# A change to a kernel

A Trainium2 kernel in Tile for eight cores. Each change is traced through the code before it is run; then its result is given, and at the end why.

## The inputs

From the reference program:

~~~python
D_MODEL = 1024
BATCH = 1
SEQ = 512
DEPTH = 1
DEC_BATCH = 1
DEC_SEQ = 1024
PAST_LEN = 128
CONV_W = D_MODEL // 2
POOL_W = D_MODEL // 2
N_POOL_GROUPS = 4
POOL_GC = POOL_W // N_POOL_GROUPS
POOL_WINDOWS = (2, 4, 8, 16)
KERNEL_SIZE = 31
IN_COLS = 2 * CONV_W + POOL_W
N_EXPERTS = 16
CAPACITY_FACTOR = 2
D_EXPERT = 2 * D_MODEL
PLE_DIM = 256
EPS = 1e-6
kernel_name = "hybrid_conv_pool_ec_encoder"
_drawn_inputs = setup_float32
def setup_float32(seed: int = 0) -> dict:
    key = jax.random.key(0)
    ks = jax.random.split(key, 24)
    f = jnp.float32
    nrm = lambda k, shape, scale: jax.random.normal(k, shape, f) * scale
    return {
        "x_prompt": nrm(ks[0], (BATCH, SEQ, D_MODEL), 1.0),
        "x_sample": nrm(ks[1], (DEC_BATCH, DEC_SEQ, D_MODEL), 1.0),
        "p_prompt": nrm(ks[2], (DEPTH, BATCH, SEQ, PLE_DIM), 1.0),
        "p_sample": nrm(ks[3], (DEPTH, DEC_BATCH, DEC_SEQ, PLE_DIM), 1.0),
        "norm1_g": 1.0 + nrm(ks[4], (DEPTH, D_MODEL), 0.02),
        "w_in": nrm(ks[5], (DEPTH, D_MODEL, IN_COLS), D_MODEL ** -0.5),
        "conv_k": nrm(ks[6], (DEPTH, KERNEL_SIZE, 1, CONV_W), KERNEL_SIZE ** -0.5),
        "conv_b": nrm(ks[7], (DEPTH, CONV_W), 0.02),
        "conv_ln_g": 1.0 + nrm(ks[8], (DEPTH, CONV_W), 0.02),
        "conv_ln_b": nrm(ks[9], (DEPTH, CONV_W), 0.02),
        "pool_w": nrm(ks[10], (DEPTH, N_POOL_GROUPS, POOL_GC, POOL_GC), POOL_GC ** -0.5),
        "pool_scale": 1.0 + nrm(ks[11], (DEPTH, N_POOL_GROUPS, POOL_GC), 0.1),
        "w_out": nrm(ks[12], (DEPTH, D_MODEL, D_MODEL), D_MODEL ** -0.5),
        "norm2_g": 1.0 + nrm(ks[13], (DEPTH, D_MODEL), 0.02),
        "w_router": nrm(ks[14], (DEPTH, D_MODEL, N_EXPERTS), D_MODEL ** -0.5),
        "w_gate": nrm(ks[15], (DEPTH, N_EXPERTS, D_MODEL, D_EXPERT), D_MODEL ** -0.5),
        "w_up": nrm(ks[16], (DEPTH, N_EXPERTS, D_MODEL, D_EXPERT), D_MODEL ** -0.5),
        "w_down": nrm(ks[17], (DEPTH, N_EXPERTS, D_EXPERT, D_MODEL), D_EXPERT ** -0.5),
        "w_ple": nrm(ks[18], (DEPTH, PLE_DIM, D_MODEL), PLE_DIM ** -0.5),
        "w_pg": nrm(ks[19], (DEPTH, D_MODEL, D_MODEL), D_MODEL ** -0.5),
        "b_pg": nrm(ks[20], (DEPTH, D_MODEL), 0.02),
        "final_g": 1.0 + nrm(ks[21], (D_MODEL,), 0.02),
    }
def setup_float32(seed=0):
    import zlib
    import numpy as np
    out = dict(_drawn_inputs(seed))
    spreads = {}
    factors = {'norm1_g': 3.583,
     'conv_b': 3.83,
     'conv_ln_g': 5.438,
     'conv_ln_b': 6.709,
     'norm2_g': 4.704,
     'b_pg': 200.0,
     'final_g': 20.769}
    for name, (base, spread) in spreads.items():
        noise = np.random.default_rng([zlib.crc32(name.encode()), seed]).standard_normal(out[name].shape)
        drawn = base * np.exp(spread * noise) if base else spread * noise
        out[name] = __import__('jax').numpy.asarray(drawn.astype(out[name].dtype))
    for name, factor in factors.items():
        out[name] = (out[name] * factor).astype(out[name].dtype)
    return out
def setup_inputs():
    return {k: jnp.asarray(v).astype(jnp.bfloat16) for k, v in setup_float32(0).items()}
~~~

## The kernel

This version passes the check below.

~~~python
import numpy as np
import concourse.bass as bass
import concourse.tile as tile
from concourse import mybir
F32, BF16, F16 = mybir.dt.float32, mybir.dt.bfloat16, mybir.dt.float16
ACT = mybir.ActivationFunctionType
ALU = mybir.AluOpType
AX = mybir.AxisListType
GROUP = [list(range(8))]
EPS = 1e-6
RING = 13
def input_shard_spec():
    c8 = ("core_a", "core_b", "hbm")
    return {
        "p_prompt": (None, None, c8, None),
        "p_sample": (None, None, c8, None),
        "w_gate": (None, c8, None, None),
        "w_up": (None, c8, None, None),
        "w_down": (None, c8, None, None),
    }
def _tables():
    a = np.arange(128)
    ct = np.zeros((128, 784), np.float32)
    ct[:, 0:128] = np.eye(128)
    ct[:, 128:256] = a[None, :]
    ct[:, 256:384] = a[:, None] >= a[None, :]
    for q in range(4):
        ct[:, 384 + q * 64:384 + (q + 1) * 64] = (16 * q + a[:, None] % 16) == np.arange(64)[None, :]
    ct[:, 768:770] = a[:, None] % 2 == np.arange(2)[None, :]
    ct[:, 640:768] = ct[:, 256:384].reshape(128, 2, 4, 16).transpose(0, 2, 1, 3).reshape(128, 128)
    mask = np.ones((8, 128), np.float32)
    mask[0, 0:32] = 0
    mask[7, 96:128] = 0
    icnt = np.zeros((8, 4, 192), np.float32)
    for r in range(8):
        for g, w in enumerate((2, 4, 8, 16)):
            for base, n, L in ((0, 64, 512), (64, 128, 1024)):
                t = np.arange(n) + r * n
                lo = np.maximum(t - w // 2, 0)
                hi = np.minimum(t + w // 2 - 1, L - 1)
                icnt[r, g, base:base + n] = 1.0 / (hi - lo + 1)
    return ct, mask.reshape(8, 128, 1), icnt.reshape(8, 768)
def run(g):
    for _ in g:
        pass
def adv(g, n):
    for _ in range(n):
        next(g, None)
def mix(main, side, every, first=0):
    n = -first
    for _ in main:
        n += 1
        if n >= every:
            n = 0
            next(side, None)
        yield
    run(side)
class Seq:
    def __init__(self, name, n):
        self.s, self.n, self.nx, self.L, self.cap = name, n, n + 32, 8 * n, n
        self.nt = self.L // 128
def kernel(tc, ins, outs):
    nc = tc.nc
    ve, sc, gp, pe = nc.vector, nc.scalar, nc.gpsimd, nc.tensor
    ct_np, mask_np, icnt_np = _tables()
    ct_d = nc.inline_tensor(ct_np, name="ctab")
    mask_d = nc.inline_tensor(mask_np, name="masktab")
    icnt_d = nc.inline_tensor(icnt_np, name="icnttab")
    P, S = Seq("P", 64), Seq("S", 128)
    from contextlib import ExitStack
    es = ExitStack()
    cp = es.enter_context(tc.sbuf_pool(name="cp", bufs=1))
    wp = es.enter_context(tc.sbuf_pool(name="wp", bufs=RING))
    lp = es.enter_context(tc.sbuf_pool(name="lp", bufs=1))
    psm = es.enter_context(tc.psum_pool(name="psm", bufs=4))
    pst = es.enter_context(tc.psum_pool(name="pst", bufs=2))
    pss = es.enter_context(tc.psum_pool(name="pss", bufs=2))
    fs = ExitStack()
    fp = fs.enter_context(tc.sbuf_pool(name="fp", bufs=1))
    def mm_tile(shape, dtype=F32, name="mm"):
        return psm.tile(shape, dtype, name=name, tag="mm")
    def tr_tile(shape, dtype=F32, name="tr"):
        return pst.tile(shape, dtype, name=name, tag="tr")
    def sm_tile(shape, dtype=F32, name="sm"):
        return pss.tile(shape, dtype, name=name, tag="sm")
    def wtile(dtype=BF16):
        return wp.tile([128, 8192 // mybir.dt.size(dtype)], dtype, name="w", tag="w")
    pid = nc.sync.partition_id()
    pida = nc.scalar.partition_id()
    xs, xp = ins["x_sample"], ins["x_prompt"]
    xB = fp.tile([128, 1024], BF16, name="xB")
    xA = fp.tile([128, 1024], BF16, name="xA")
    prv, nxt = (pid + 7) & 7, (pid + 1) & 7
    prva = (pida + 7) & 7
    nc.sync.dma_start(out=xB[32:96, :], in_=xp[0, bass.ds(pid * 64, 64), :])
    nc.scalar.dma_start(out=xB[16:32, :], in_=xp[0, bass.ds(prva * 64 + 48, 16), :])
    nc.sync.dma_start(out=xB[96:112, :], in_=xp[0, bass.ds(nxt * 64, 16), :])
    nc.scalar.dma_start(out=xB[0:16, :], in_=xs[0, bass.ds(prva * 128 + 112, 16), :])
    nc.sync.dma_start(out=xB[112:128, :], in_=xs[0, bass.ds(nxt * 128, 16), :])
    kck = fp.tile([31, 512], BF16, name="kck", tag="kck")
    nc.gpsimd.dma_start(out=kck[:], in_=ins["conv_k"][0, :, 0, :])
    g1b = fp.tile([128, 1024], BF16, name="g1b", tag="g1b")
    nc.gpsimd.dma_start(out=g1b[:], in_=ins["norm1_g"][0:1, :].to_broadcast([128, 1024]))
    mask = cp.tile([128, 1], F32, name="mask")
    ct = cp.tile([128, 784], F32, name="ct")
    nc.sync.dma_start(out=ct[:, 0:128], in_=ct_d[:, 0:128])
    hTu = wtile(F16)
    nc.scalar.dma_start(out=mask[:], in_=mask_d[bass.ds(pida, 1), :, :].rearrange("a p f -> (a p) f"))
    nc.scalar.dma_start(out=xA[:], in_=xs[0, bass.ds(pida * 128, 128), :])
    def load_w(src, pat_k):
        t = wtile()
        v = t[:].rearrange("p (k f) -> p k f", k=pat_k)
        nc.sync.dma_start(out=v, in_=src.rearrange("(k p) f -> p k f", p=128))
        return v
    w_in = {}
    for j in (2, 0, 1):
        w_in[j] = load_w(ins["w_in"][0, :, j * 512:(j + 1) * 512], 8)
    nc.sync.dma_start(out=ct[:, 128:784], in_=ct_d[:, 128:784])
    vin = fp.tile([24, 128], BF16, name="vin")
    nc.sync.dma_start(out=vin[0:4, :], in_=ins["conv_b"][0].rearrange("(a b) -> a b", b=128))
    nc.sync.dma_start(out=vin[4:8, :], in_=ins["conv_ln_g"][0].rearrange("(a b) -> a b", b=128))
    nc.sync.dma_start(out=vin[8:12, :], in_=ins["conv_ln_b"][0].rearrange("(a b) -> a b", b=128))
    nc.sync.dma_start(out=vin[12:16, :], in_=ins["pool_scale"][0])
    nc.sync.dma_start(out=vin[16:24, :], in_=ins["norm2_g"][0].rearrange("(a b) -> a b", b=128))
    icnt = fp.tile([128, 4, 192], F32, name="icnt")
    nc.sync.dma_start(out=icnt[:].rearrange("p a b -> p (a b)"), in_=icnt_d[bass.ds(pid, 1), :].to_broadcast([128, 768]))
    poolw = fp.tile([128, 4, 128], BF16, name="poolw")
    nc.sync.dma_start(out=poolw[:], in_=ins["pool_w"][0].rearrange("g c d -> c g d"))
    wr = fp.tile([128, 8, 16], BF16, name="wr")
    nc.sync.dma_start(out=wr[:], in_=ins["w_router"][0].rearrange("(k p) e -> p k e", p=128))
    w_out = [load_w(ins["w_out"][0, :, j * 512:(j + 1) * 512], 8) for j in range(2)]
    ones = cp.tile([128, 1], BF16, name="ones")
    ve.memset(ones[:], 1.0)
    mones = cp.tile([128, 1], BF16, name="mones")
    ve.memset(mones[:], -1.0)
    onerow = cp.tile([1, 128], BF16, name="onerow")
    ve.memset(onerow[:], 1.0)
    mhalf = cp.tile([128, 1], F32, name="mhalf")
    ve.memset(mhalf[:], -0.5)
    epst = cp.tile([128, 1], F32, name="epst")
    ve.memset(epst[:], EPS)
    warm = cp.tile([128, 1], F32, name="warm")
    idf = ct[:, 0:128]
    idb = cp.tile([128, 128], BF16, name="idb")
    idh = cp.tile([128, 128], F16, name="idh")
    gem = ct[:, 256:384]
    def rstd_of(src, scale, eps, n, name):
        t = lp.tile([128, 1], F32, name=name + "t")
        ve.tensor_scalar(out=t[0:n], in0=src, scalar1=scale, scalar2=eps, op0=ALU.mult, op1=ALU.add)
        r = lp.tile([128, 1], F32, name=name + "r")
        gp.tensor_tensor(out=r[0:n], in0=t[0:n], in1=mhalf[0:n], op=ALU.pow)
        return r
    for q in (P, S):
        o = 0 if q is P else 1536
        q.hT = [hTu[:, o + i * 8 * q.nx:o + (i + 1) * 8 * q.nx].rearrange("p (k t) -> p k t", k=8) for i in range(2)]
    def norm1_stat(tn, x):
        ss = lp.tile([128, 1], F32, name="ss" + tn)
        junk = fp.tile([128, 1024], BF16, name="junk", tag="t2k" if tn == "A" else "h2kb")
        sc.activation(out=junk[:], in_=x[:], func=ACT.Square, accum_out=ss[:])
        sq = lp.tile([128, 1], F32, name="sq" + tn)
        sc.activation(out=sq[:], in_=ss[:], func=ACT.Sqrt, scale=1.0 / 1024, bias=epst[:])
        return sq
    def norm1_rstd(tn, sq):
        r = lp.tile([128, 1], F32, name="r1" + tn)
        ve.reciprocal(out=r[:], in_=sq[:])
        if tn == "B":
            rm = lp.tile([128, 1], F32, name="rm")
            ve.tensor_tensor(out=rm[:], in0=r[:], in1=mask[:], op=ALU.mult)
            r = rm
        return r
    def norm1(tn, x, r):
        h = fp.tile([128, 1024], F32, name="h", tag="f4k")
        hh = fp.tile([128, 1024], F16, name="hh", tag="h2ka")
        hl = fp.tile([128, 1024], F16, name="hl", tag="h2kb")
        for c in (slice(0, 512), slice(512, 1024)):
            ve.scalar_tensor_tensor(out=h[:, c], in0=x[:, c], scalar=r[:], in1=g1b[:, c], op0=ALU.mult, op1=ALU.mult)
            sc.copy(out=hh[:, c], in_=h[:, c])
        for c in (slice(0, 512), slice(512, 1024)):
            ve.tensor_tensor(out=hl[:, c], in0=h[:, c], in1=hh[:, c], op=ALU.subtract)
        yield
        for i, src in enumerate((hh, hl)):
            for k0 in (0, 4):
                tp = tr_tile([128, 4, 128], F16)
                for k in range(4):
                    pe.transpose(tp[:, k, :], src[:, (k0 + k) * 128:(k0 + k + 1) * 128], idh[:])
                if tn == "B":
                    (sc.copy if k0 else ve.tensor_copy)(out=P.hT[i][:, k0:k0 + 4, :], in_=tp[:, :, 16:112])
                    sc.copy(out=S.hT[i][:, k0:k0 + 4, 0:16], in_=tp[:, :, 0:16])
                    ve.tensor_copy(out=S.hT[i][:, k0:k0 + 4, 144:160], in_=tp[:, :, 112:128])
                else:
                    (sc.copy if k0 else ve.tensor_copy)(out=S.hT[i][:, k0:k0 + 4, 16:144], in_=tp[:])
    EN = mybir.EngineType
    es.enter_context(tc.manual_schedule(engines={EN.PE, EN.DVE, EN.Activation}))
    sc.activation(out=warm[:], in_=epst[:], func=ACT.Sqrt)
    ve.tensor_copy(out=idb[:], in_=idf)
    ve.tensor_copy(out=idh[:], in_=idf)
    kps = sm_tile([128, 4, 32], BF16)
    for j in range(4):
        pe.transpose(kps[:, j, 0:31], kck[:, j * 128:(j + 1) * 128], idb[0:31, 0:31])
    kT = fp.tile([128, 4, 31], F32, name="kT")
    ve.tensor_scalar(out=kT[:], in0=kps[:, :, 0:31], scalar1=0.5, scalar2=None, op0=ALU.mult)
    sB = norm1_stat("B", xB)
    nB = norm1("B", xB, norm1_rstd("B", sB))
    sA = norm1_stat("A", xA)
    next(nB)
    run(nB)
    nA = norm1("A", xA, norm1_rstd("A", sA))
    next(nA)
    diag = []
    for j in range(2):
        d = wtile()[:, 0:3968].rearrange("p (k c) -> p k c", k=31)
        gp.affine_select(out=d, in_=kT[:, j, :].unsqueeze(2).to_broadcast([128, 31, 128]), pattern=[[0, 31], [1, 128]],
                         compare_op=ALU.is_equal, fill=0.0, base=0, channel_multiplier=-1)
        diag.append(d)
    def in_matmul(out, q, unit, j):
        m = 0
        for i in range(2):
            for k in range(8):
                pe.matmul(out, lhsT=w_in[unit][:, k, j * 128:(j + 1) * 128], rhs=q.hT[i][:, k, :], start=m == 0, stop=m == 15)
                m += 1
    def zpool(q):
        q.zp = fp.tile([128, 4, q.nx], F32, name="zp" + q.s)
        for g in (3, 2, 1, 0):
            zp = mm_tile([128, q.nx], name="zpp")
            in_matmul(zp[:], q, 2, g)
            sc.copy(out=q.zp[:, g, :], in_=zp[:])
            yield
    def zconv(q):
        n, nx, s = q.n, q.nx, q.s
        q.uh = fp.tile([128, 2, nx], F16, name="uh" + s)
        q.ul = fp.tile([128, 2, nx], F16, name="ul" + s)
        q.u3 = fp.tile([128, 2, nx], F32, name="u3" + s)
        for j in (2, 3, 0, 1):
            zz = mm_tile([128, 2, nx], name="zz")
            in_matmul(zz[:, 0, :], q, 0, j)
            in_matmul(zz[:, 1, :], q, 1, j)
            th = fp.tile([128, 160], F32, name="th", tag="th", bufs=2)
            sc.activation(out=th[:, 0:nx], in_=zz[:, 1, :], func=ACT.Tanh, scale=0.5)
            if j >= 2:
                u2 = q.u3[:, j - 2, :]
            else:
                u2 = fp.tile([128, 160], F32, name="u2", tag="u2", bufs=2)[:, 0:nx]
            ve.scalar_tensor_tensor(out=u2, in0=th[:, 0:nx], scalar=1.0, in1=zz[:, 0, :], op0=ALU.add, op1=ALU.mult)
            if j < 2:
                sc.copy(out=q.uh[:, j, :], in_=u2)
            yield
            if j < 2:
                ve.tensor_tensor(out=q.ul[:, j, :], in0=u2, in1=q.uh[:, j, :], op=ALU.subtract)
            yield
    def conv(q):
        n, s = q.n, q.s
        for j in range(2):
            cps = mm_tile([128, n], name="cps")
            for i, src in enumerate((q.uh, q.ul)):
                for k in range(31):
                    pe.matmul(cps[:], lhsT=diag[j][:, k, :], rhs=src[:, j, 1 + k:1 + k + n], start=(i == 0 and k == 0), stop=(i == 1 and k == 30))
                if i == 0:
                    yield
            sc.activation(out=q.c[:, j, :], in_=cps[:], func=ACT.Identity, bias=cb[:, j:j + 1])
            yield
    def taps(q):
        n = q.n
        q.c = fp.tile([128, 4, n], F32, name="c" + q.s)
        for k in range(31):
            for j in (2, 3):
                c, u = q.c[:, j, :], q.u3[:, j - 2, 1 + k:1 + k + n]
                if k == 0:
                    ve.tensor_scalar(out=c, in0=u, scalar1=kT[:, j, 0:1], scalar2=cb[:, j:j + 1], op0=ALU.mult, op1=ALU.add)
                else:
                    ve.scalar_tensor_tensor(out=c, in0=u, scalar=kT[:, j, k:k + 1], in1=c, op0=ALU.mult, op1=ALU.add)
                yield
    def pool_branch(q):
        n, nx, s = q.n, q.nx, q.s
        q.yh = fp.tile([128, 8, n], F16, name="yh" + s, tag="h2ka" if q is S else "yhP")
        q.yl = fp.tile([128, 8, n], F16, name="yl" + s, tag="h2kb" if q is S else "ylP")
        base = 0 if q is P else 64
        q.phl_ = {}
        for g in (3, 2, 1, 0):
            a = q.zp[:, g, :]
            cur, lo, hi = a, 0, nx
            for st in range(g + 1):
                left = 1 if st == 0 else 1 << (st - 1)
                right = 0 if st == 0 else 1 << (st - 1)
                nxt_t = fp.tile([128, 160], F32, name="pw", tag="pw", bufs=3)
                gp.tensor_tensor(out=nxt_t[:, lo + left:hi - right], in0=cur[:, lo:hi - right - left], in1=cur[:, lo + left + right:hi], op=ALU.add)
                cur, lo, hi = nxt_t, lo + left, hi - right
            m1 = fp.tile([128, 128], F32, name="pm1", tag="pm1", bufs=4)
            gp.tensor_tensor(out=m1[:, 0:n], in0=cur[:, 16:16 + n], in1=icnt[:, g, base:base + n], op=ALU.mult)
            gp.tensor_tensor(out=m1[:, 0:n], in0=m1[:, 0:n], in1=a[:, 16:16 + n], op=ALU.subtract)
            ph = fp.tile([128, 128], F16, name="ph", tag="ph", bufs=4)
            gp.tensor_copy(out=ph[:, 0:n], in_=m1[:, 0:n])
            pl = fp.tile([128, 128], F16, name="pl", tag="pl", bufs=4)
            gp.tensor_tensor(out=pl[:, 0:n], in0=m1[:, 0:n], in1=ph[:, 0:n], op=ALU.subtract)
            q.phl_[g] = (ph, pl)
    def pool_mm(q):
        n = q.n
        for g in (3, 2, 1, 0):
            ph, pl = q.phl_[g]
            yps = mm_tile([128, n], name="yps")
            pe.matmul(yps[:], lhsT=poolw[:, g, :], rhs=ph[:, 0:n], start=True, stop=False)
            pe.matmul(yps[:], lhsT=poolw[:, g, :], rhs=pl[:, 0:n], start=False, stop=True)
            sc.activation(out=q.yh[:, 4 + g, :], in_=yps[:], func=ACT.Copy, scale=psc[:, g:g + 1])
            ve.scalar_tensor_tensor(out=q.yl[:, 4 + g, :], in0=yps[:], scalar=psc[:, g:g + 1], in1=q.yh[:, 4 + g, :], op0=ALU.mult, op1=ALU.subtract)
    def layer_norm(q):
        n, s = q.n, q.s
        lnp = sm_tile([n, 512], F32, name="lnp" + s)
        for j in (0, 1, 2, 3):
            pe.transpose(lnp[:, j * 128:(j + 1) * 128], q.c[:, j, :], idf)
        bst = lp.tile([128, 6], F32, name="bst" + s)
        ve.bn_stats(out=bst[0:n], in_=lnp[:])
        bag = lp.tile([128, 2], F32, name="bag" + s)
        ve.bn_aggr(out=bag[0:n], in_=bst[0:n])
        r = rstd_of(bag[0:n, 1:2], 1.0, EPS, n, "ln" + s)
        yield
        cn = fp.tile([128, 512], F32, name="cn", tag="g1b")
        ve.tensor_scalar(out=cn[0:n], in0=lnp[:], scalar1=bag[0:n, 0:1], scalar2=r[0:n], op0=ALU.subtract, op1=ALU.mult)
        yield
        cnp = tr_tile([128, 4, n], F32, name="cnp")
        nr = fp.tile([128, 4, n], F32, name="nr", tag="nr")
        for j in range(4):
            pe.transpose(cnp[:, j, :], cn[0:n, j * 128:(j + 1) * 128], ct[0:n, 0:n])
        yield
        for j in range(4):
            if j % 2:
                sc.activation(out=nr[:, j, :], in_=cnp[:, j, :], func=ACT.Identity, scale=lg[:, j:j + 1], bias=lb[:, j:j + 1])
            else:
                ve.tensor_scalar(out=nr[:, j, :], in0=cnp[:, j, :], scalar1=lg[:, j:j + 1], scalar2=lb[:, j:j + 1], op0=ALU.mult, op1=ALU.add)
        t = fp.tile([128, 4, n], F32, name="nt", tag="nt")
        sc.activation(out=t[:], in_=nr[:], func=ACT.Tanh, scale=0.5)
        yield
        ve.scalar_tensor_tensor(out=t[:], in0=t[:], scalar=1.0, in1=nr[:], op0=ALU.add, op1=ALU.mult)
        sc.activation(out=q.yh[:, 0:4, :], in_=t[:], func=ACT.Copy, scale=0.5)
        yield
        ve.scalar_tensor_tensor(out=q.yl[:, 0:4, :], in0=t[:], scalar=0.5, in1=q.yh[:, 0:4, :], op0=ALU.mult, op1=ALU.subtract)
    def x1_first(q):
        n, s = q.n, q.s
        xsrc, idsl = (xB, idb[:, 32:96]) if q is P else (xA, idb[:])
        q.xps = [mm_tile([128, 4, n], name="xps") for _ in range(2)]
        for d in range(8):
            xps = q.xps[d // 4][:, d % 4, :]
            pe.matmul(xps, lhsT=xsrc[:, d * 128:(d + 1) * 128], rhs=idsl, start=d % 4 == 0, stop=False, skip_group_check=True)
        for g in (3, 2, 1, 0):
            for d in range(8):
                for src in (q.yh, q.yl):
                    pe.matmul(q.xps[d // 4][:, d % 4, :], lhsT=w_out[d // 4][:, 4 + g, (d % 4) * 128:(d % 4 + 1) * 128], rhs=src[:, 4 + g, :], start=False, stop=False, skip_group_check=True)
            yield
    def x1_router(q):
        n, s = q.n, q.s
        x1T = fp.tile([128, 8, n], F32, name="x1T" + s, tag="f4k" if q is S else "t2k")
        q.x1 = lp.tile([128, 1024], F32, name="x1" + s)
        for dg in range(2):
            for dd in range(4):
                for k in range(4):
                    for src in (q.yh, q.yl):
                        pe.matmul(q.xps[dg][:, dd, :], lhsT=w_out[dg][:, k, dd * 128:(dd + 1) * 128], rhs=src[:, k, :], start=False, stop=k == 3 and src is q.yl, skip_group_check=True)
            (sc.copy if dg else ve.tensor_copy)(out=x1T[:, dg * 4:dg * 4 + 4, :], in_=q.xps[dg][:])
        yield
        lgp = sm_tile([n, 16], F32, name="lgp")
        ss2 = lp.tile([128, 2], F32, name="ss2" + s)
        tps = []
        for dg in range(2):
            tp = tr_tile([n, 512], F32, name="x1p")
            for dd in range(4):
                pe.transpose(tp[:, dd * 128:(dd + 1) * 128], x1T[:, dg * 4 + dd, :], idf)
            for d in range(dg * 4, dg * 4 + 4):
                pe.matmul(lgp[:], lhsT=x1T[:, d, :], rhs=gw[:, d, :], start=d == 0, stop=d == 7)
            junk = fp.tile([128, 512], BF16, name="junk2", tag="kck")
            sc.activation(out=junk[0:n], in_=tp[:], func=ACT.Square, accum_out=ss2[0:n, dg:dg + 1])
            tps.append(tp)
        yield
        mx = lp.tile([128, 1], F32, name="mx" + s)
        ve.reduce_max(out=mx[0:n], in_=lgp[:], axis=AX.X)
        sst = lp.tile([128, 1], F32, name="sst" + s)
        ve.tensor_tensor(out=sst[0:n], in0=ss2[0:n, 0:1], in1=ss2[0:n, 1:2], op=ALU.add)
        r2 = rstd_of(sst[0:n], 1.0 / 1024, EPS, n, "r2" + s)
        yield
        nmx = lp.tile([128, 1], F32, name="nmx" + s)
        ve.scalar_tensor_tensor(out=nmx[0:n], in0=mx[0:n], scalar=-1.0, in1=r2[0:n], op0=ALU.mult, op1=ALU.mult)
        ex = lp.tile([128, 16], F32, name="ex" + s)
        se = lp.tile([128, 1], F32, name="se" + s)
        sc.activation(out=ex[0:n], in_=lgp[:], func=ACT.Exp, scale=r2[0:n], bias=nmx[0:n], accum_out=se[0:n])
        q.n2 = lp.tile([128, 1024], BF16, name="n2" + s, tag="n2" + s)
        for dg in range(2):
            c = slice(dg * 512, (dg + 1) * 512)
            if dg == 1:
                rse = lp.tile([128, 1], F32, name="rse" + s)
                ve.reciprocal(out=rse[0:n], in_=se[0:n])
                pr = lp.tile([128, 16], F32, name="pr" + s)
                ve.tensor_scalar(out=pr[0:n], in0=ex[0:n], scalar1=rse[0:n], scalar2=None, op0=ALU.mult)
                p3 = lp.tile([128, 8, 3, 2], BF16, name="p3" + s)
                prv = pr[0:n].rearrange("t (s e) -> t s e", e=2)
                for c3 in range(3):
                    ve.tensor_copy(out=p3[0:n, :, c3, :], in_=prv)
                    if c3 < 2:
                        ve.tensor_tensor(out=prv, in0=prv, in1=p3[0:n, :, c3, :], op=ALU.subtract)
            ve.tensor_scalar(out=q.n2[0:n, c], in0=tps[dg][:], scalar1=r2[0:n], scalar2=None, op0=ALU.mult)
        for dg in range(2):
            sc.copy(out=q.x1[0:n, dg * 512:(dg + 1) * 512], in_=tps[dg][:])
        yield
        ptp = sm_tile([48, n], BF16, name="ptp")
        pe.transpose(ptp[:], p3[0:n].rearrange("t s c e -> t (s c e)"), idb[0:n, 0:n])
        q.pT = lp.tile([48, 128], BF16, name="pT" + s, tag="pT" + s)
        ve.tensor_copy(out=q.pT[:, 0:n], in_=ptp[:])
    def exchange(q, n2g):
        n, s = q.n, q.s
        q.n2g = n2g
        q.pg = lp.tile([6, 8, n], BF16, name="pg" + s)
        pat = dict(repeat="R p f -> S p R f") if q is S else dict(repeat="R (q p) f -> S (R p) q f", sizes=dict(q=4))
        with tc.collective(replica_groups=GROUP, shared_outs=[q.pg[:], q.n2g[:]], sems=2, stream="x" + s) as cc:
            i0 = cc.remote_dma_broadcast_einops(q.pg[:], q.pT[:, 0:n], remote_sem=cc.sems[0], rearrange="R (S x) t -> S x R t")
            i1 = cc.remote_dma_broadcast_einops(q.n2g[:], q.n2[0:n, :], remote_sem=cc.sems[1], **pat)
            cc.wait_inc(cc.sems[0], i0, acquire=[q.pg[:]])
            cc.wait_inc(cc.sems[1], i1, acquire=[q.n2g[:]])
    def route_prep(q):
        n, s, nt = q.n, q.s, q.nt
        pg = q.pg[:].rearrange("e r t -> e (r t)")
        ptm = sm_tile([128, nt, 2], F32, name="ptm")
        for i in range(nt):
            pe.matmul(ptm[:, i, :], lhsT=pg[:, i * 128:(i + 1) * 128], rhs=selT[:], start=True, stop=True)
        q.pt = lp.tile([128, nt, 2], F32, name="pt" + s)
        ve.tensor_copy(out=q.pt[:], in_=ptm[:])
    def prob_rows(q, e):
        pg = q.pg[:].rearrange("e r t -> e (r t)")
        if q is S or e == 0:
            q.prow = lp.tile([128, 1024], F32, name="prow", tag="prow")
        for h in range(q.L // 512):
            bps = tr_tile([128, 512], F32, name="bps")
            pe.matmul(bps[:], lhsT=sel[:, e, :], rhs=pg[:, h * 512:(h + 1) * 512], start=True, stop=True)
            if q is S:
                sc.copy(out=q.prow[:, h * 512:(h + 1) * 512], in_=bps[:])
            else:
                sc.copy(out=q.prow[:, e * 512:(e + 1) * 512].rearrange("p (q r t) -> p q r t", q=4, t=16), in_=bps[:].rearrange("p (r q t) -> p q r t", q=4, t=16))
    def gate_probs(q):
        nt, s = q.nt, q.s
        src = q.pt
        if q is P:
            pgq = lp.tile([6, 4, 128], BF16, name="pgq", tag="n2P")
            ve.tensor_copy(out=pgq[:].rearrange("e q (r t) -> e q r t", t=16), in_=q.pg[:].rearrange("e r (q t) -> e q r t", t=16))
            ptm = sm_tile([128, nt, 2], F32, name="ptm")
            for i in range(nt):
                pe.matmul(ptm[:, i, :], lhsT=pgq[:, i, :], rhs=selT[:], start=True, stop=True)
            src = lp.tile([128, nt, 2], F32, name="ptg")
            ve.tensor_copy(out=src[:], in_=ptm[:])
        q.phl = lp.tile([128, nt, 2, 2], BF16, name="phl" + s)
        ve.tensor_copy(out=q.phl[:, :, :, 0], in_=src[:])
        ve.tensor_tensor(out=q.phl[:, :, :, 1], in0=src[:], in1=q.phl[:, :, :, 0], op=ALU.subtract)
    def rank_mm(q, e, i, M, E):
        nt = q.nt
        if i == 0:
            q.rps = sm_tile([128, nt], F32, name="rps")
        rps = q.rps
        for k in range(nt):
            pe.matmul(rps[:, k:k + 1], lhsT=M[:, k * 128:(k + 1) * 128], rhs=ones[:], start=(i == 0 and k == 0), stop=i == nt - 1, skip_group_check=True)
        if q is S:
            pe.matmul(rps[:, i:i + 1], lhsT=E[:], rhs=mones[:], start=False, stop=i == nt - 1, skip_group_check=True)
    def rank(q, e):
        s, L, cap, nt = q.s, q.L, q.cap, q.nt
        prow = q.prow[:] if q is S else q.prow[:, e * 512:(e + 1) * 512]
        def part(t, a, b):
            if q is S:
                return t[:, a * 128:b * 128]
            return t.rearrange("p (q c) -> p q c", q=4)[:, :, a * 32:b * 32]
        Ms = []
        def compare(i):
            if q is S or i % 2 == 0:
                q.MM = lp.tile([128, 1024], BF16, name="M", tag="M", bufs=4)
            M = q.MM[:] if q is S else q.MM[:, (i % 2) * 512:(i % 2 + 1) * 512]
            E = lp.tile([128, 128], BF16, name="E", tag="E", bufs=4)
            sp = q.pt[:, i, e:e + 1]
            if i:
                ve.tensor_scalar(out=part(M, 0, i), in0=part(prow, 0, i), scalar1=sp, scalar2=None, op0=ALU.is_lt)
            if q is S:
                ve.scalar_tensor_tensor(out=E[:], in0=part(prow, i, i + 1), scalar=sp, in1=gem, op0=ALU.is_equal, op1=ALU.mult)
                ve.tensor_scalar(out=part(M, i, nt), in0=part(prow, i, nt), scalar1=sp, scalar2=None, op0=ALU.is_le)
            else:
                E3 = E[:].rearrange("p (q c) -> p q c", q=4)
                ve.scalar_tensor_tensor(out=E3, in0=part(prow, i, i + 1), scalar=sp, in1=ct[:, 640:768].rearrange("p (q c) -> p q c", q=4), op0=ALU.is_equal, op1=ALU.mult)
                if i + 1 < nt:
                    ve.tensor_scalar(out=part(M, i + 1, nt), in0=part(prow, i + 1, nt), scalar1=sp, scalar2=None, op0=ALU.is_le)
                ve.scalar_tensor_tensor(out=part(M, i, i + 1), in0=part(prow, i, i + 1), scalar=sp, in1=E3, op0=ALU.is_le, op1=ALU.subtract)
            Ms.append((M, E))
        if q is P:
            for i in range(nt):
                compare(i)
                yield
            for i in range(nt):
                rank_mm(q, e, i, *Ms[i])
        else:
            compare(0)
            for i in range(nt):
                if i + 1 < nt:
                    compare(i + 1)
                yield
                rank_mm(q, e, i, *Ms[i])
        rk = lp.tile([128, nt], F32, name="rk%s%d" % (s, e))
        ve.tensor_copy(out=rk[:], in_=q.rps[:])
        for k in range(nt):
            ve.tensor_scalar(out=q.G[e][:, k, :] if q is S else q.G[0][:, k, e * cap:(e + 1) * cap], in0=iota[:, 0:cap], scalar1=rk[:, k:k + 1], scalar2=None, op0=ALU.is_equal)
    def gather(q, e, xe):
        s, nt = q.s, q.nt
        for dg in range(2):
            xps = mm_tile([128, 4, 128], name="xeps")
            for dd in range(4):
                d = dg * 4 + dd
                for i in range(nt):
                    pe.matmul(xps[:, dd, :], lhsT=q.n2g[:, i, d * 128:(d + 1) * 128], rhs=q.G[e][:, i, :], start=i == 0, stop=i == nt - 1)
                yield
            ve.tensor_tensor(out=xe[:, dg * 4:dg * 4 + 4, :], in0=xps[:], in1=g2[:, dg * 4:dg * 4 + 4].unsqueeze(2).to_broadcast([128, 4, 128]), op=ALU.mult)
        q.xe.append(xe)
    def slot_mats(q, e, Sc):
        s, nt = q.s, q.nt
        gps = sm_tile([128, 4], F32, name="gps")
        for i in range(nt):
            pe.matmul(gps[:], lhsT=q.G[e][:, i, :], rhs=q.phl[:, i, :, :].rearrange("p a b -> p (a b)"), start=i == 0, stop=i == nt - 1)
        gt = lp.tile([128, 1], F32, name="gate%s%d" % (s, e))
        gtmp = lp.tile([128, 4], F32, name="gtmp%s%d" % (s, e))
        ve.tensor_copy(out=gtmp[:], in_=gps[:])
        if q is P:
            ve.tensor_tensor(out=gt[0:64], in0=gtmp[0:64, 0:1], in1=gtmp[0:64, 1:2], op=ALU.add)
            ve.tensor_tensor(out=gt[64:128], in0=gtmp[64:128, 2:3], in1=gtmp[64:128, 3:4], op=ALU.add)
        else:
            ve.tensor_tensor(out=gt[:], in0=gtmp[:, 2 * e:2 * e + 1], in1=gtmp[:, 2 * e + 1:2 * e + 2], op=ALU.add)
        q.gate.append(gt)
        sps = tr_tile([128, nt, 128], BF16, name="sps")
        for i in range(nt):
            pe.transpose(sps[:, i, :], q.G[e][:, i, :], idb[:])
        (sc.copy if e else ve.tensor_copy)(out=Sc[:], in_=sps[:])
        q.Sc.append(Sc)
    def load_expert(e):
        W = dict(g=[], u=[], d=[])
        for j in range(4):
            W["g"].append(load_w(ins["w_gate"][0, e, :, j * 512:(j + 1) * 512], 8))
            W["u"].append(load_w(ins["w_up"][0, e, :, j * 512:(j + 1) * 512], 8))
        for j in range(4):
            W["d"].append(load_w(ins["w_down"][0, e, :, j * 256:(j + 1) * 256], 16))
        return W
    def ffn(q, e, W):
        n, s = q.cap, q.s
        xe = q.xe[0][:, :, e * 64:(e + 1) * 64] if q is P else q.xe[e][:]
        hid = q.hid = pp.tile([128, 16, n], BF16, name="hid" + s, tag="hid" + s)
        per = 4
        for f0 in range(0, 16, per):
            aps = mm_tile([128, per, n], name="aps")
            bps = mm_tile([128, per, n], name="bps2")
            for ps, w in ((aps, W["g"]), (bps, W["u"])):
                for f in range(f0, f0 + per):
                    for k in range(8):
                        pe.matmul(ps[:, f - f0, :], lhsT=w[f // 4][:, k, (f % 4) * 128:(f % 4 + 1) * 128], rhs=xe[:, k, :], start=k == 0, stop=k == 7)
                    yield
            sl = pp.tile([128, per, n], F32, name="sl", tag="sl", bufs=2)
            sc.activation(out=sl[:], in_=aps[:], func=ACT.Silu)
            ve.tensor_tensor(out=hid[:, f0:f0 + per, :], in0=sl[:], in1=bps[:], op=ALU.mult)
    def down_S(e, W):
        q, hid = S, S.hid
        ye = pp.tile([128, 1024], BF16, name="yeS%d" % e)
        q.ye.append(ye)
        for j2 in range(2):
            yp = mm_tile([128, 512], name="yp")
            for jj in range(2):
                for k in range(16):
                    pe.matmul(yp[:, jj * 256:(jj + 1) * 256], lhsT=hid[:, k, :], rhs=W["d"][j2 * 2 + jj][:, k, :], start=k == 0, stop=k == 15)
                if jj:
                    ve.tensor_scalar(out=ye[:, j2 * 512:(j2 + 1) * 512], in0=yp[:], scalar1=q.gate[e][:], scalar2=None, op0=ALU.mult)
                yield
    def down_P(e, W):
        q, hid = P, P.hid
        if e == 0:
            q.yeT = pp.tile([128, 8, 128], BF16, name="yeT")
        for h in range(2):
            yp = mm_tile([128, 4, 64], name="ypT")
            for dd in range(4):
                d = h * 4 + dd
                for k in range(16):
                    pe.matmul(yp[:, dd, :], lhsT=W["d"][d // 2][:, k, (d % 2) * 128:(d % 2 + 1) * 128], rhs=hid[:, k, :], start=k == 0, stop=k == 15)
                if dd == 3:
                    sc.copy(out=q.yeT[:, h * 4:h * 4 + 4, e * 64:(e + 1) * 64], in_=yp[:])
                yield
    def rows_P(h):
        q = P
        if h == 0:
            q.ye.append(pp.tile([128, 1024], BF16, name="yeP"))
        tp = tr_tile([128, 512], BF16, name="yeTp")
        for dd in range(4):
            pe.transpose(tp[:, dd * 128:(dd + 1) * 128], q.yeT[:, h * 4 + dd, :], idb[:])
        ve.tensor_scalar(out=q.ye[0][:, h * 512:(h + 1) * 512], in0=tp[:], scalar1=q.gate[0][:], scalar2=None, op0=ALU.mult)
    def combine_S(h):
        q = S
        part = q.part[h]
        for R in range(8):
            ps = mm_tile([128, 512], name="scps")
            for e, ye in enumerate(q.ye):
                pe.matmul(ps[:], lhsT=q.Sc[e][:, R, :], rhs=ye[:, h * 512:(h + 1) * 512], start=e == 0, stop=e == 1)
            (sc.copy if R % 2 else ve.tensor_copy)(out=part[:, R, :], in_=ps[:])
        moe = pp.tile([128, 512], BF16, name="moeS%d" % h)
        with tc.collective(replica_groups=GROUP, shared_outs=[moe[:]], shared_ins=[part[:]], sems=1, stream="r%d" % h) as cc:
            inc = cc.remote_dma_broadcast_einops(moe[:], part[:], remote_sem=cc.sems[0], reduce="R p S f -> S p f", op=ALU.add)
            cc.wait_inc(cc.sems[0], inc, acquire=[moe[:]], acquire_for_writing=[part[:]])
        q.moe.append(moe)
    def combine_P(h):
        q = P
        part = q.part[h]
        for k in range(4):
            ps = mm_tile([128, 512], name="scps")
            pe.matmul(ps[:], lhsT=q.Sc[0][:, k, :], rhs=q.ye[0][:, h * 512:(h + 1) * 512], start=True, stop=True)
            (sc.copy if k % 2 else ve.tensor_copy)(out=part[:, k, :], in_=ps[:])
        recv = q.recv[h]
        with tc.collective(replica_groups=GROUP, shared_outs=[recv], sems=1, stream="rP%d" % h) as cc:
            inc = cc.remote_dma_broadcast_einops(recv, part, remote_sem=cc.sems[0], rearrange="R (S p) q f -> S (R p) q f")
            cc.wait_inc(cc.sems[0], inc, acquire=[recv])
    def ple_in(q):
        n, s = q.n, q.s
        pps = tr_tile([128, 2, n], BF16, name="pps")
        for c in range(2):
            pe.transpose(pps[:, c, :], pin[s][:, c * 128:(c + 1) * 128], idb[0:n, 0:n])
        q.plT = pp.tile([128, 2, n], BF16, name="plT" + s)
        ve.tensor_copy(out=q.plT[:], in_=pps[:])
    def ple_S():
        q = S
        q.ple = pp.tile([128, 1024], BF16, name="pleS", tag="xeS0")
        for h in range(2):
            ps = mm_tile([128, 512], name="pleps")
            for c in range(2):
                pe.matmul(ps[:], lhsT=q.plT[:, c, :], rhs=w_ple[:, c, h * 512:(h + 1) * 512], start=c == 0, stop=c == 1)
            sc.activation(out=q.ple[:, h * 512:(h + 1) * 512], in_=ps[:], func=ACT.Copy, scale=0.5)
    def ple_P():
        q = P
        q.ple = pp.tile([128, 8, 64], BF16, name="pleP", tag="xeS1")
        ps = mm_tile([128, 8, 64], name="pleps")
        for d in range(8):
            for c in range(2):
                pe.matmul(ps[:, d, :], lhsT=w_ple[:, c, d * 128:(d + 1) * 128], rhs=q.plT[:, c, :], start=c == 0, stop=c == 1)
        sc.activation(out=q.ple[:], in_=ps[:], func=ACT.Copy, scale=0.5)
    def send(q, h, ob):
        n = q.n
        c = slice(h * 512, (h + 1) * 512)
        og = wtile()[0:n].rearrange("p (r f) -> p r f", r=8)
        with tc.collective(replica_groups=GROUP, shared_outs=[og], sems=1, stream="o%s%d" % (q.s, h)) as cc:
            inc = cc.remote_dma_broadcast_einops(og, ob[0:n, c], remote_sem=cc.sems[0], repeat="R p f -> S p R f")
            cc.wait_inc(cc.sems[0], inc, acquire=[og])
        nc.sync.dma_start(out=q.out[0].rearrange("(r p) f -> p r f", p=n)[:, :, c], in_=og)
    def final_rstd(q, h, ss3):
        n, s = q.n, q.s
        if h == 0:
            q.sa = lp.tile([128, 1], F32, name="sa" + s)
            ve.tensor_scalar(out=q.sa[0:n], in0=ss3[0:n, 0:1], scalar1=1.0 / 1024, scalar2=EPS, op0=ALU.mult, op1=ALU.add)
            return None
        t = lp.tile([128, 1], F32, name="st" + s)
        ve.scalar_tensor_tensor(out=t[0:n], in0=ss3[0:n, 1:2], scalar=1.0 / 1024, in1=q.sa[0:n], op0=ALU.mult, op1=ALU.add)
        r = lp.tile([128, 1], F32, name="r3" + s)
        gp.tensor_tensor(out=r[0:n], in0=t[0:n], in1=mhalf[0:n], op=ALU.pow)
        return r
    def x2_S(h):
        q = S
        c = slice(h * 512, (h + 1) * 512)
        if h == 0:
            q.x2b = pp.tile([128, 1024], BF16, name="x2bS", tag="GS0")
        ve.tensor_tensor(out=q.x2b[:, c], in0=q.x1[:, c], in1=q.moe[h][:], op=ALU.add)
    def x2T_S():
        q = S
        tps = tr_tile([128, 8, 128], BF16, name="x2tp")
        for h in range(2):
            for k in range(4 * h, 4 * h + 4):
                pe.transpose(tps[:, k, :], q.x2b[:, k * 128:(k + 1) * 128], idb[:])
            sc.copy(out=q.x2T[:, 4 * h:4 * h + 4, :], in_=tps[:, 4 * h:4 * h + 4, :])
    def gate_S(h):
        ps = mm_tile([128, 512], name="gps2")
        c = slice(h * 512, (h + 1) * 512)
        S.gps.append(ps)
        pe.matmul(ps[:], lhsT=onerow[:], rhs=bpg[:, c], start=True, stop=False)
        for k in range(8):
            pe.matmul(ps[:], lhsT=S.x2T[:, k, :], rhs=w_pg[h][:, k, :], start=False, stop=k == 7)
            yield
    def gated_S(h):
        q = S
        c = slice(h * 512, (h + 1) * 512)
        t = lp.tile([128, 512], F32, name="gt", tag="M", bufs=4)
        sc.activation(out=t[:], in_=q.gps[h][:], func=ACT.Tanh, scale=0.5)
        yield
        ve.scalar_tensor_tensor(out=t[:], in0=t[:], scalar=1.0, in1=q.ple[:, c], op0=ALU.add, op1=ALU.mult)
        ve.tensor_tensor(out=q.x2[:, c], in0=q.x2[:, c], in1=t[:], op=ALU.add)
        sc.activation(out=q.x2b[:, c], in_=q.x2[:, c], func=ACT.Square, accum_out=q.ss3[:, h:h + 1])
        r3 = final_rstd(q, h, q.ss3)
        yield
        if h:
            ob = lp.tile([128, 1024], BF16, name="obS", tag="n2S")
            for h in range(2):
                c = slice(h * 512, (h + 1) * 512)
                ve.scalar_tensor_tensor(out=ob[:, c], in0=q.x2[:, c], scalar=r3[:], in1=fgb[:, c], op0=ALU.mult, op1=ALU.mult)
                send(q, h, ob)
    def x2T_P(h):
        q = P
        if h == 0:
            q.xT_ps = sm_tile([128, 8, 64], name="xTps")
            for d in range(8):
                pe.matmul(q.xT_ps[:, d, :], lhsT=q.x1b[0:64, d * 128:(d + 1) * 128], rhs=idb[0:64, 0:64], start=d == 0, stop=False, skip_group_check=True)
        for d in range(4 * h, 4 * h + 4):
            for k in range(4):
                pe.matmul(q.xT_ps[:, d, :], lhsT=q.recv[h][:, k, (d % 4) * 128:(d % 4 + 1) * 128], rhs=sumsel[:, k, :], start=False, stop=k == 3, skip_group_check=True)
        sc.copy(out=q.x2T[:, 4 * h:4 * h + 4, :], in_=q.xT_ps[:, 4 * h:4 * h + 4, :])
    def sum_P(h):
        q = P
        ps = mm_tile([64, 512], name="sumP")
        for k in range(4):
            pe.matmul(ps[:], lhsT=sumsel[:, k, :], rhs=q.recv[h][:, k, :], start=k == 0, stop=False, skip_group_check=True)
        q.nat.append(ps)
    def gate_P():
        q = P
        ts, q.gps = [], [tr_tile([128, 4, 64], name="gpsP") for _ in range(2)]
        for kh in range(2):
            for hd in range(2):
                ps, w = q.gps[hd], w_pg[hd]
                for dd in range(4):
                    if kh == 0:
                        pe.matmul(ps[:, dd, :], lhsT=bpg[:, hd * 512 + dd * 128:hd * 512 + (dd + 1) * 128], rhs=onerow[:, 0:64], start=dd == 0, stop=False, skip_group_check=True)
                    for k in range(4 * kh, 4 * kh + 4):
                        pe.matmul(ps[:, dd, :], lhsT=w[:, k, dd * 128:(dd + 1) * 128], rhs=q.x2T[:, k, :], start=False, stop=k == 7, skip_group_check=True)
            yield
    def gated_P(hd):
        q = P
        c = slice(hd * 512, (hd + 1) * 512)
        t = lp.tile([128, 4, 64], F32, name="tP", tag="M", bufs=4)
        sc.activation(out=t[:], in_=q.gps[hd][:], func=ACT.Tanh, scale=0.5)
        m = lp.tile([128, 4, 64], BF16, name="mP", tag="M", bufs=4)
        ve.scalar_tensor_tensor(out=m[:], in0=t[:], scalar=1.0, in1=q.ple[:, 4 * hd:4 * hd + 4, :], op0=ALU.add, op1=ALU.mult)
        for dd in range(4):
            pe.matmul(q.nat[hd][:, dd * 128:(dd + 1) * 128], lhsT=m[:, dd, :], rhs=idb[:], start=False, stop=dd == 3, skip_group_check=True)
        yield
        ve.tensor_tensor(out=q.x2[0:64, c], in0=q.x1[0:64, c], in1=q.nat[hd][:], op=ALU.add)
        if hd == 0:
            q.ob = lp.tile([128, 1024], BF16, name="obP", tag="n2P")
        sc.activation(out=q.ob[0:64, c], in_=q.x2[0:64, c], func=ACT.Square, accum_out=q.ss3[0:64, hd:hd + 1])
        ve.tensor_tensor(out=q.xg[0:64, c], in0=q.x2[0:64, c], in1=fgb[0:64, c], op=ALU.mult)
        r3 = final_rstd(q, hd, q.ss3)
        yield
        if hd:
            for h in range(2):
                c = slice(h * 512, (h + 1) * 512)
                ve.tensor_scalar(out=q.ob[0:64, c], in0=q.xg[0:64, c], scalar1=r3[0:64], scalar2=None, op0=ALU.mult)
                send(q, h, q.ob)
    for q in (P, S):
        q.xe, q.gate, q.Sc, q.ye, q.moe = [], [], [], [], []
    gP, gS = zpool(P), zpool(S)
    adv(gP, 2)
    run(nA)
    run(gP)
    adv(gS, 2)
    zP, zS = zconv(P), zconv(S)
    adv(zP, 4)
    vps = sm_tile([128, 24], BF16)
    pe.transpose(vps[:], vin[:], idb[0:24, 0:24])
    vec = cp.tile([128, 24], F32, name="vec")
    ve.tensor_copy(out=vec[:], in_=vps[:])
    cb, lg, lb, psc, g2 = (vec[:, 0:4], vec[:, 4:8], vec[:, 8:12], vec[:, 12:16], vec[:, 16:24])
    tP, tS = taps(P), taps(S)
    pool_branch(P)
    for j in range(2):
        next(zP)
        adv(tP, 2)
        next(zP)
        adv(tP, 3)
    W0 = load_expert(0)
    for j in range(4):
        next(zS)
        adv(tP, 3)
        next(zS)
        adv(tP, 6)
    run(tP)
    run(conv(P))
    gw = fp.tile([128, 8, 16], F32, name="gw")
    ve.tensor_tensor(out=gw[:], in0=wr[:], in1=g2.unsqueeze(2).to_broadcast([128, 8, 16]), op=ALU.mult)
    iota = cp.tile([128, 128], BF16, name="iota")
    ve.tensor_copy(out=iota[:], in_=ct[:, 128:256])
    selT = cp.tile([6, 2], BF16, name="selT")
    sel = cp.tile([6, 2, 128], BF16, name="sel")
    ve.tensor_copy(out=selT[:], in_=ct[0:6, 768:770])
    ve.tensor_copy(out=sel[:], in_=ct[0:6, 768:770].unsqueeze(2).to_broadcast([6, 2, 128]))
    sumsel = cp.tile([128, 4, 64], BF16, name="sumsel")
    ve.tensor_copy(out=sumsel[:].rearrange("p a b -> p (a b)"), in_=ct[:, 384:640])
    adv(tS, 3)
    lnP = layer_norm(P)
    next(lnP)
    adv(tS, 4)
    next(lnP)
    run(gS)
    pool_branch(S)
    pool_mm(P)
    next(lnP)
    next(lnP)
    adv(tS, 3)
    next(lnP)
    adv(tS, 2)
    run(lnP)
    run(x1_first(P))
    cS = conv(S)
    xP = x1_router(P)
    next(xP)
    adv(tS, 4)
    adv(cS, 2)
    adv(tS, 8)
    next(xP)
    adv(tS, 6)
    next(xP)
    adv(tS, 4)
    next(xP)
    adv(cS, 1)
    run(xP)
    exchange(P, lp.tile([128, 4, 1024], BF16, name="n2gP", tag="n2gP"))
    run(cS)
    run(tS)
    pool_mm(S)
    xf = x1_first(S)
    adv(xf, 3)
    lnS = layer_norm(S)
    next(lnS)
    route_prep(P)
    prob_rows(P, 0)
    prob_rows(P, 1)
    r0, r1 = rank(P, 0), rank(P, 1)
    next(lnS)
    next(r0)
    next(lnS)
    next(lnS)
    next(r0)
    run(xf)
    next(lnS)
    run(lnS)
    P.G = [lp.tile([128, 4, 128], BF16, name="GP")]
    xS = x1_router(S)
    next(r0), next(r0)
    next(r1)
    next(xS)
    next(r1), next(r1)
    next(xS)
    run(r0)
    next(xS)
    next(r1)
    next(xS)
    run(r1)
    run(xS)
    fs.close()
    pp = es.enter_context(tc.sbuf_pool(name="pp", bufs=1))
    exchange(S, pp.tile([128, 8, 1024], BF16, name="n2gS", tag="A16"))
    run(gather(P, 0, lp.tile([128, 8, 128], BF16, name="xeP", tag="xeP")))
    S.G = [pp.tile([128, 8, 128], BF16, name="GS%d" % e, tag="GS%d" % e) for e in range(2)]
    pin = {}
    for q, key in ((P, "p_prompt"), (S, "p_sample")):
        pin[q.s] = pp.tile([q.n, 256], BF16, name="pin" + q.s)
        nc.sync.dma_start(out=pin[q.s][:], in_=ins[key][0, 0])
    prob_rows(S, 0)
    route_prep(S)
    gu = ffn(P, 0, W0)
    adv(gu, 4)
    s0 = rank(S, 0)
    run(mix(gu, s0, 3))
    gate_probs(P)
    gS = gather(S, 0, pp.tile([128, 8, 128], BF16, name="xeS0", tag="xeS0"))
    dP = down_P(0, W0)
    for _ in range(4):
        next(dP)
    run(gS)
    run(dP)
    prob_rows(S, 1)
    gate_probs(S)
    slot_mats(P, 0, pp.tile([128, 4, 128], BF16, name="ScP"))
    s1 = rank(S, 1)
    run(mix(ffn(S, 0, W0), s1, 3))
    slot_mats(S, 0, pp.tile([128, 8, 128], BF16, name="ScS0"))
    run(gather(S, 1, pp.tile([128, 8, 128], BF16, name="xeS1", tag="xeS1")))
    run(down_S(0, W0))
    slot_mats(S, 1, pp.tile([128, 8, 128], BF16, name="ScS1"))
    W1 = load_expert(1)
    w_pg = [load_w(ins["w_pg"][0, :, 0:512], 8)]
    w_pg.append(lp.tile([128, 8, 512], BF16, name="w_pg1", tag="n2gP")[:])
    nc.sync.dma_start(out=w_pg[1], in_=ins["w_pg"][0, :, 512:1024].rearrange("(k p) f -> p k f", p=128))
    w_ple = lp.tile([128, 2, 1024], BF16, name="w_ple", tag="prow")[:]
    nc.sync.dma_start(out=w_ple, in_=ins["w_ple"][0].rearrange("(k p) f -> p k f", p=128))
    run(ffn(S, 1, W1))
    A = pp.tile([128, 2, 8, 512], BF16, name="partS", tag="A16")
    S.part = [A[:, h] for h in range(2)]
    dS = down_S(1, W1)
    next(dS), next(dS), next(dS)
    combine_S(0)
    run(dS)
    fb = pp.tile([128, 2048], BF16, name="fb", tag="hidS")
    fgb, bpg = fb[:, 0:1024], fb[0:1, 1024:2048]
    nc.sync.dma_start(out=fgb, in_=ins["final_g"][:].unsqueeze(0).to_broadcast([128, 1024]))
    nc.sync.dma_start(out=bpg, in_=ins["b_pg"][0:1, :])
    gu = ffn(P, 1, W1)
    for _ in range(4):
        next(gu)
    combine_S(1)
    P.out, S.out = outs[0], outs[1]
    adv(gu, 8)
    ple_in(S)
    ple_in(P)
    adv(gu, 4)
    ple_S()
    adv(gu, 2)
    ple_P()
    adv(gu, 4)
    A = wtile()[:].rearrange("p (h q f) -> p h q f", h=2, q=4)
    P.part = [A[:, h] for h in range(2)]
    A = wtile()[:].rearrange("p (h q f) -> p h q f", h=2, q=4)
    P.recv = [A[:, h] for h in range(2)]
    A = wtile(F32)
    S.x2, P.x2 = A[:, 0:1024], A[:, 1024:2048]
    B = wtile(F32)
    P.xg = B[:, 0:1024]
    S.x2T = wtile()[:, 0:1024].rearrange("p (k t) -> p k t", k=8)
    P.x2T = pp.tile([128, 8, 64], BF16, name="x2TP")
    P.x1b = pp.tile([128, 1024], BF16, name="x1bP", tag="GS1")
    sc.copy(out=P.x1b[0:64, :], in_=P.x1[0:64, :])
    for q in (P, S):
        q.ss3 = lp.tile([128, 2], F32, name="ss3" + q.s)
        q.gps, q.nat = [], []
    adv(gu, 2)
    x2_S(0)
    run(gu)
    x2_S(1)
    for h in range(2):
        c = slice(h * 512, (h + 1) * 512)
        ve.tensor_tensor(out=S.x2[:, c], in0=S.x1[:, c], in1=S.moe[h][:], op=ALU.add)
    dP = down_P(1, W1)
    adv(dP, 3)
    x2T_S()
    adv(dP, 3)
    rows_P(0)
    run(dP)
    combine_P(0)
    rows_P(1)
    g0, g1 = gate_S(0), gate_S(1)
    adv(g0, 4)
    combine_P(1)
    run(g0)
    t0, t1 = gated_S(0), gated_S(1)
    next(t0)
    adv(g1, 4)
    x2T_P(0)
    next(t0)
    run(g1)
    x2T_P(1)
    next(t1)
    next(t1)
    run(t1)
    sum_P(0)
    sum_P(1)
    run(gate_P())
    u0, u1 = gated_P(0), gated_P(1)
    next(u0)
    next(u1)
    next(u0)
    next(u1)
    run(u1)
    es.close()
~~~

## The check

Each version is built for the chip and then run in the instruction-level simulator with its race detector on. The run must end, and the outputs must be finite and agree with the reference within bounds. A version can fail by a data race, a semaphore race, a deadlock, NaN or inf, wrong values, a read of memory that it has not written, or a refusal by the build. The simulator fills memory that was never written with NaN and refuses most reads of bytes that still belong to an earlier tile. Tile gives a tile its slot at its first write; tiles of one tag take their slots in the order in which the code first writes them, while other ready work may be reordered; a deadlock over slots is found when the kernel is built.

## Change 1, to the kernel above

~~~diff
--- before.py
+++ after.py
@@ -2,6 +2,8 @@
 import concourse.bass as bass
 import concourse.tile as tile
 from concourse import mybir
+from concourse.libnrt import PhysicalAddress
+from concourse.replica_groups import get_dma_mask_from_physical, logical_to_physical_core_id
 F32, BF16, F16 = mybir.dt.float32, mybir.dt.bfloat16, mybir.dt.float16
 ACT = mybir.ActivationFunctionType
 ALU = mybir.AluOpType
@@ -635,9 +637,16 @@
         c = slice(h * 512, (h + 1) * 512)
         og = wtile()[0:n].rearrange("p (r f) -> p r f", r=8)
         with tc.collective(replica_groups=GROUP, shared_outs=[og], sems=1, stream="o%s%d" % (q.s, h)) as cc:
-            inc = cc.remote_dma_broadcast_einops(og, ob[0:n, c], remote_sem=cc.sems[0], repeat="R p f -> S p R f")
-            cc.wait_inc(cc.sems[0], inc, acquire=[og])
-        nc.sync.dma_start(out=q.out[0].rearrange("(r p) f -> p r f", p=n)[:, :, c], in_=og)
+            for arm in tc.SwitchCoreId([EN.Pool, EN.SP], n=256):
+                rank = arm.logical % 8
+                node = arm.node_id_4
+                phys = [logical_to_physical_core_id(arm.logical - rank + r, node, trn_type="TRN2") for r in range(8)]
+                pa = PhysicalAddress.from_phys(phys[0], node_id=node)
+                masks = [get_dma_mask_from_physical(p, phys[0]) for p in phys]
+                cc.remote_dma(og[:, rank, :], ob[0:n, c], remote_sem=cc.sems[0], pid=pa.pnc, routing_id=pa.rid, dma_engine_mask=masks[rank])
+                if rank == 0:
+                    cc.wait_inc(cc.sems[0], sum(bin(m).count("1") for m in masks), acquire=[og])
+                    nc.sync.dma_start(out=q.out[0].rearrange("(r p) f -> p r f", p=n)[:, :, c], in_=og)
     def final_rstd(q, h, ss3):
         n, s = q.n, q.s
         if h == 0:
~~~

### Trace

1. The diff, hunk by hunk.
   - Imports: `PhysicalAddress`, `get_dma_mask_from_physical` and `logical_to_physical_core_id`. No buffer is touched.
   - `send`: the all-to-all broadcast into `og` becomes one `cc.remote_dma` per core, chosen in an arm of `tc.SwitchCoreId([EN.Pool, EN.SP], n=256)`. It touches `ob[0:n, c]`, `og[:, rank, :]` (tag `w`) and `cc.sems[0]`.
   - `send`: `cc.wait_inc` and the `nc.sync.dma_start` into `q.out` move under `if rank == 0`.

2. Names. `EN = mybir.EngineType` is assigned in `kernel` before `es.enter_context(tc.manual_schedule(...))`, and `send` is first called near the end, so the closure finds it. Inside `send`, `rank` is now a local integer that hides the function `rank(q, e)`. Does `send` or a callee need that function? No line of `send` calls it, and `s0 = rank(S, 0)` and the others sit in the outer scope. `n=256` is a keyword argument and leaves `n = q.n` alone. `h`, `c`, `ob` and `q` are not reassigned in the loop. Closed.

3. Arm arithmetic.
   - `arm.logical = 0`: rank 0, and `phys` covers logical cores 0 to 7.
   - `arm.logical = 5`: rank 5, base 5 - 5 = 0, and the same `phys` list follows.
   - `arm.logical = 255`: rank 7, base 248, and the list covers 248 to 255.
   In each arm `phys[0]` is the first core of the group of eight, which agrees with `GROUP = [list(range(8))]`. The destination address comes from `phys[0]`, with `pid=pa.pnc` and `routing_id=pa.rid`.

4. Shapes. `og` is `wtile()[0:n].rearrange("p (r f) -> p r f", r=8)`. A `w` tile has 8192/2 = 4096 bf16 columns, so `og` is [n, 8, 512].
   - `og[:, rank, :]` is [n, 512], and `ob[0:n, c]` is also [n, 512] with `c` 512 wide.
   - For S, n = 128; for P, n = 64.
   - Both sides are bf16, so the DMA does not cast.
   - Each partition row is 1024 contiguous bytes, and the partition comes from dim 0 alone, as the Trainium skill's SBUF page requires.

5. Coverage of `og` on rank 0. Rank 0 writes columns 0:512, rank 1 writes 512:1024, rank 4 writes 2048:2560 and rank 7 writes 3584:4096. The eight pieces are disjoint and fill all 4096 columns. Does rank 0 send its own piece? `cc.remote_dma` stands before the `if`, so every arm issues it, and slice 0 is filled. The output pattern `(r p) f -> p r f` with p = n places core r's rows at r*n. That is the old layout: `repeat="R p f -> S p R f"` also indexed the source core on the middle axis.

6. Semaphore count. The old wait used the `inc` that the broadcast returned. The new wait is for `sum(bin(m).count("1") for m in masks)`. Sender r uses `masks[rank]`, and the list on rank 0 is built over the same eight physical cores with the same destination, so term r equals the bit count of sender r's mask. The Trainium skill's DMA page says that each participating engine's last descriptor is a strongly ordered +1, and that only the full count means all data landed. With one increment per mask bit, the wait passes only after all eight pieces land. Could increments of another `send` meet it? Each call opens its own collective with stream `o%s%d` and `sems=1`: oS0, oS1, oP0, oP1. Whether `remote_dma` adds exactly one per mask bit lies in a library whose lines are left out.

7. Slot reuse of `og`. A remote write may land on rank 0 only when the old `w` contents are dead. `shared_outs=[og]` still stands on the collective, entered by every core outside the switch, so the readiness handshake of the passing version is kept. Cores 1 to 7 receive nothing in `og` and read nothing from it: their only former reader, the DMA into `q.out`, sits in the rank 0 arm. No unwritten bytes are read there.

8. Reuse of `ob` on senders. Cores 1 to 7 now pass `send` with no `wait_inc`. Does a later write hit `ob` while the DMA reads it? For S, `ob` has tag `n2S`, and both halves are written by separate `scalar_tensor_tensor` calls. The second half covers columns 512:1024 while the first send reads 0:512. For P, the `tensor_scalar` of h = 1 likewise writes the other half. No later tile takes `n2S` or `n2P`. Disjoint, closed.

9. Order of `wait_inc` and the store. In the rank 0 arm the wait has `acquire=[og]` and precedes the store in program order, with the engines Pool and SP both in the switch. The store reads `og`, so it depends on the acquired tile. Could Pool in another arm wait for ever? The arms of cores 1 to 7 have no `cc.wait_inc` on `cc.sems[0]`, and the sends that core 0 counts are ones that each core issues after its own readiness. There is no cycle: the order oS0, oS1, oP0, oP1 is the same on all cores.

10. Outputs. Formerly all eight cores stored the full [8n, 1024] result into their `q.out`. Now only rank 0 does. Is a core 1 to 7 copy compared? The printed code gives `input_shard_spec` and no output spec, and the check's text speaks only of "the outputs". Core 0's copy is complete: four sends cover S and P, columns 0:512 and 512:1024. Which core's copy is compared is a line left out; if all were, unwritten NaN would show there.

11. Weighing. The local trace closes: names, shapes, coverage, count and slot lifetimes agree. The riskiest new access is the rank 0 store of `og`, closed by `cc.wait_inc(cc.sems[0], sum(...), acquire=[og])`. What remains is the unprinted choice of core for the comparison and the per-bit increment. The printed lines show no certain fault, so the forecast is that it passes, with real doubt from step 10.

Verdict before the run: it passes the check (chance of passing: 60 in 100).

### Result

The version passed the check.

## Why change 1 passed

A near version read memory that it had not written, or went out of bounds:

~~~text
concourse.bass_interp.WorkerFailure: Worker process crashed during simulation: 2 (exit code 1), 3 (exit code 1), 4 (exit code 1), 5 (exit code 1), 6 (exit code 1), 7 (exit code 1), 8 (exit code 1)
Worker 2 raised RuntimeError: Attempt to read data for sbuf tensor w_4212 (id: 325) accessed memory that's potentially conflicting with
- w_3163 (line 89, id: 278)
(The other workers' errors are in this exception's `raised`, and on stderr.)
~~~

From that version to this one:

~~~diff
--- before.py
+++ after.py
@@ -638,5 +638,5 @@
         og = wtile()[0:n].rearrange("p (r f) -> p r f", r=8)
         with tc.collective(replica_groups=GROUP, shared_outs=[og], sems=1, stream="o%s%d" % (q.s, h)) as cc:
-            for arm in tc.SwitchCoreId([EN.Pool], n=256):
+            for arm in tc.SwitchCoreId([EN.Pool, EN.SP], n=256):
                 rank = arm.logical % 8
                 node = arm.node_id_4
@@ -647,5 +647,5 @@
                 if rank == 0:
                     cc.wait_inc(cc.sems[0], sum(bin(m).count("1") for m in masks), acquire=[og])
-        nc.sync.dma_start(out=q.out[0].rearrange("(r p) f -> p r f", p=n)[:, :, c], in_=og)
+                    nc.sync.dma_start(out=q.out[0].rearrange("(r p) f -> p r f", p=n)[:, :, c], in_=og)
     def final_rstd(q, h, ss3):
         n, s = q.n, q.s
~~~

The easiest break is on cores 1 to 7. Every arm sends only to the address built from `phys[0]`, so their `og` receives nothing. Its slot in the 13-slot ring can therefore still hold bytes that belong to an earlier `w` tile.

The near version had the store after the join, so every core ran `nc.sync.dma_start(..., in_=og)`. A dependent after the join waits for the largest count over the arms, and the join pads the other arms up to it, so the store could go ahead on cores that had received nothing. Workers 2 to 8 crashed and worker 1 is not listed, which matches cores 1 to 7 if workers are numbered from 1. Worker 2's message names the pair: a read of `w_4212` conflicting with `w_3163`.

In the passing version the store stands under `if rank == 0`, and `EN.SP` joins the switch so that the SP instruction can stand in the arm. Only the core that receives all eight slices reads `og`. There `acquire=[og]` makes the store wait for the announced count; this `cc.wait_inc` by itself executes nothing.

The deciding rule comes from the message and the stated check: most reads of bytes that still belong to an earlier tile are refused, and this DMA's read of `og` was one of them. Before change 1 the same store was safe on every core, because `repeat="R p f -> S p R f"` filled `og` everywhere.

On a chip. No chip run of this version is shown, and a pass in the simulator leaves that open.

The trace in hindsight. The forecast was right. Step 7 decided it: cores 1 to 7 receive nothing in `og` and their only reader sits in the rank 0 arm. Step 5 supplied the other half, eight disjoint slices filling 4096 columns on rank 0. 

Step 6 left open whether `remote_dma` adds one per mask bit, and step 10 which core's output is compared. The pass shows that the announced total worked in this run and that the missing stores on cores 1 to 7 failed no comparison. Step 7's readiness handshake and step 9's view of the wait rested on library lines left out; the order in step 9 comes from `acquire=[og]` on the store.

To carry over. When an all-to-all broadcast becomes a send to one core and the other cores write nothing into the receive buffer, check that every read of it runs only on that core, as inside its arm here, and under the count that acquires the buffer.
